# A change to a kernel

A Trainium2 kernel in raw Bass. Each change is traced through the code before it is run; then its result is given, and at the end why.

## The inputs

From the reference program:

~~~python
D_MODEL = 2048
BATCH = 1
SEQ = 256
DEPTH = 2
DEC_BATCH = 8
DEC_SEQ = 1
PAST_LEN = 1024
PAGE_SIZE = 128
CONV_CH = 1024
CONV_WIDTH = 31
CONV_STATE = CONV_WIDTH - 1
MLA_HEADS = 8
QK_NOPE = 128
QK_ROPE = 64
V_DIM = 128
MLA_WIDTH = MLA_HEADS * V_DIM
Q_LORA = 512
KV_LORA = 256
MLA_SCALE = (QK_NOPE + QK_ROPE) ** -0.5
ROPE_BASE = 10000.0
Q_BLOCK = 128
MIX_WIDTH = CONV_CH + MLA_WIDTH
IN_SPLITS = (CONV_CH, CONV_CH, CONV_CH, Q_LORA, KV_LORA, QK_ROPE, MLA_WIDTH)
IN_COLS = 3 * CONV_CH + Q_LORA + KV_LORA + QK_ROPE + MLA_WIDTH
N_MEM = 256
MEM_HEADS = 4
MEM_HEAD_DIM = 128
MEM_WIDTH = MEM_HEADS * MEM_HEAD_DIM
MEM_SCALE = MEM_HEAD_DIM ** -0.5
EPS = 1e-6
kernel_name = "hymba_conformer_mla_memxattn_step"
~~~

The reference program's inputs, by name, type and shape:

~~~text
x_prompt: float32 [1, 256, 2048]
x_sample: float32 [8, 1, 2048]
mem_prompt: float32 [1, 256, 2048]
cache_kv_latent: float32 [80, 2, 128, 256]
cache_k_rope: float32 [80, 2, 128, 64]
state_conv: float32 [8, 2, 30, 1024]
cache_mem_k: float32 [8, 2, 256, 4, 128]
cache_mem_v: float32 [8, 2, 256, 4, 128]
page_table: int32 [8, 8]
norm_mix_pre: float32 [2, 2048]
w_in: float32 [2, 2048, 4928]
conv_w: float32 [2, 31, 1024]
conv_b: float32 [2, 1024]
conv_ln_g: float32 [2, 1024]
conv_ln_b: float32 [2, 1024]
q_norm_g: float32 [2, 512]
w_uq: float32 [2, 512, 8, 192]
kv_norm_g: float32 [2, 256]
w_uk: float32 [2, 256, 8, 128]
w_uv: float32 [2, 256, 8, 128]
w_out: float32 [2, 2048, 2048]
norm_mix_post: float32 [2, 2048]
norm_x_pre: float32 [2, 2048]
norm_mem: float32 [2, 2048]
w_xq: float32 [2, 2048, 4, 128]
w_mk: float32 [2, 2048, 4, 128]
w_mv: float32 [2, 2048, 4, 128]
w_xo: float32 [2, 4, 128, 2048]
norm_x_post: float32 [2, 2048]
~~~

## The kernel

This version passes the check below. Parts that the changes do not touch are left out, as marked.

~~~python
import numpy as np
import concourse.bass as bass
from concourse import mybir
F32 = mybir.dt.float32
F32R = mybir.dt.float32r
I32 = mybir.dt.int32
ALU = mybir.AluOpType
ACT = mybir.ActivationFunctionType
AX = mybir.AxisListType.X
ds = bass.ds
P = 128
D = 2048
KC = D // P
TP = 256
NB = 8
T = TP + NB
# ... lines 17 to 31 left out
COL_KV = COL_Q + QL
COL_KPE = COL_KV + KVL
COL_GM = COL_KPE + DR
G_MIX, G_POST, G_XPRE, G_MEM, G_XPOST, C_B, LN_G, LN_B, G_Q, G_KV = 0, 16, 32, 48, 64, 80, 88, 96, 104, 108
NPAR = 110
NU = 72
NG = 84
U_KPE, U_HEAD, U_MK, U_OUT, U_MV, U_XQ, U_XO = 6, 8, 40, 44, 60, 64, 68
NST = 2
CHAIN_LAYER = 339
class Count:
    def __init__(self, nc, name, n, first=0):
        self.sem, self.n, self.first = nc.alloc_semaphore(name), n, first
    def at(self, l, k):
        return l * self.n + (k + self.first)
class Chain:
    def __init__(self, nc, eng, name, n):
        self.eng, self.sem, self.n, self.k, self.l = eng, nc.alloc_semaphore(name), n, 0, 0
    def step(self, ins):
        ins.then_inc(self.sem, 1)
        self.k += 1
        return self.k
    def wait(self, k=None):
        self.eng.wait_ge(self.sem, self.l * self.n + (self.k if k is None else k))
NP = NB // 2
PR = 32 + NB
QUADS, NCH = NB // 4, 8
PP = 2
KEYS = PP * PAGE
def build(nc, A, O):
    def sb(name, shape, dt=F32):
        return nc.alloc_sbuf_tensor(name, shape, dt)
    xT = sb("xT", [P, KC, T])
    whi = sb("whi", [P, 2, D], F32R)
    wlo = sb("wlo", [P, 2, D], F32R)
    stage = sb("stage", [P, NST, D])
    ident = sb("ident", [P, P])
    ones = sb("ones", [P, P])
    fold = sb("fold", [P, P])
    epsv = sb("epsv", [P, 1])
    cosT = sb("cosT", [P, T])
    sinT = sb("sinT", [P, T])
    cmask = sb("cmask", [P, 384])
    dmask = sb("dmask", [P, QUADS * NB])
    ptab = sb("ptab", [1, NB * NPAGE], I32)
    parall = sb("parall", [P, L, NPAR])
    lnh = sb("lnh", [P, 16])
    cwall = sb("cwall", [P, L, CC * CW])
    stdS = sb("stdS", [P, T])
    rs = sb("rs", [P, T])
    sqs = sb("sqs", [P, T])
    rowq = sb("rowq", [P, 8])
    rowr = sb("rowr", [P, 8])
    kvT = sb("kvT", [P, 2, T])
    kpeT = sb("kpeT", [P, T])
    cnew = sb("cnew", [NB, KVL])
    kpn = sb("kpn", [NB, DR])
    QLt = sb("QLt", [P, 2, NB, H])
    QPt = sb("QPt", [P, NB, H])
    OL = sb("OL", [P, 2, H, NB])
    SGD = sb("SGD", [P, H, NB])
    UT = sb("UT", [P, CC, CS + NB])
    uext = sb("uext", [P, CS + T])
    sm = sb("sm", [P, 16])
    smD = sb("smD", [P, 2, 8])
    ABYTES = KC * T * 4
    BASE = (nc.sbuf_base + 31) // 32 * 32
    def at(name, shape, off, dt=F32):
        n = int(np.prod(shape[1:])) * 4
        assert BASE + off + n <= nc.sbuf_usable_end, (name, BASE + off + n - nc.sbuf_usable_end)
        return nc.alloc_sbuf_tensor_at(name, shape, dt, offset=BASE + off)
    A0, A1, B0, B1, W = 0, ABYTES, 2 * ABYTES, 3 * ABYTES, 4 * ABYTES
    M = W + 42016
    HALF = ABYTES // 2
    Ahi = at("Ahi", [P, KC, T], A0, F32R)
    Alo = at("Alo", [P, KC, T], A1, F32R)
    Bhi = at("Bhi", [P, KC, T], B0, F32R)
    Blo = at("Blo", [P, KC, T], B1, F32R)
    xN = at("xN", [P, 2, D], B0)
    xsN = at("xsN", [NB, D], B1)
    memN = [at(f"memN{t}", [P, D], M + 4 * D * t) for t in range(2)]
    diag = at("diag", [P, T], W + 40960)
    junk = nc.alloc_sbuf_tensor_at("junk", [P, D], mybir.dt.bfloat16, offset=BASE + W)
    junkM = nc.alloc_sbuf_tensor_at("junkM", [P, D], mybir.dt.bfloat16, offset=BASE + B0 + HALF + 2 * T * 4)
    prow = at("prow", [NPAR, L, P], B1 + 8192)
    cwN = [at(f"cwN{e}", [CW, CONV_CH], W + (20096, 33888)[e]) for e in range(L)]
    yR = [at(f"yR{t}", [P, D], (M, A0 + 4096)[t]) for t in range(2)]
    ysN = at("ysN", [NB, D], A0 + 16384)
    convY = at("convY", [P, CC, T], B0)
    sgc = at("sgc", [P, CC, T], B1)
    sqq = at("sqq", [P, 6, T], B0 + HALF)
    kvO = at("kvO", [P, 2, KVL], B0 + HALF + 6 * T * 4)
    ctxN = at("ctxN", [120, 2, CONV_CH], B1 + HALF)
    convctx = at("convctx", [P, CC, NB, CS], W)
    wuqN = at("wuqN", [P, 4, 2, DN], W + 7680)
    wuqR = at("wuqR", [P, 4, 2 * DR], W + 11776)
    wuk = at("wuk", [P, 2, 2, DN], W + 13824)
    qT = at("qT", [P, 4, T], W + 15872)
    a2 = at("a2", [P, T], W + 20096)
    tb = at("tb", [P, T], W + 21152)
    acc = [at(f"acc{e}", [P, TP], W + 22208 + 1024 * e) for e in range(2)]
    tg = at("tg", [P, T], W + 25376)
    g2 = at("g2", [P, T], W + 26432)
    sg = at("sg", [P, T], W + 27488)
    mf = at("mf", [P, TP], W + 40992)
    qnS = at("qnS", [P, T], W + 28672)
    qpr = at("qpr", [P, T], W + 29728)
    qsw = at("qsw", [P, T], W + 30784)
    kvS = at("kvS", [P, 512], W + 31840)
    sS = at("sS", [P, 384], W + 33888)
    pTS = at("pTS", [P, 384], W + 35424)
    wukT = [at(f"wukT{g}", [P, 256], o) for g, o in enumerate((W + 36960, W + 24256, B1 + 15 * T * 4, B0 + 15 * T * 4))]
    qlS = at("qlS", [96 + NB, KVL], W + 36960)
    qn8 = at("qn8", [P, 4, NB], W + 28544)
    kpO = at("kpO", [P, 2, DR], W + 29184)
    wuv = at("wuv", [P, 2, 2, DV], W + 38496)
    CPO = ((W, W + 4096), (W + 10240, W + 14336), (M, M + 8704))
    KRO = (W + 8192, W + 18432, M + 4096)
    cp = [[at(f"cp{e}_{pp}", [P, 4, KVL], CPO[e][pp]) for pp in range(PP)] for e in range(3)]
    kr = [at(f"kr{e}", [P, PP, 4, DR], KRO[e]) for e in range(3)]
    KT = at("KT", [P, 2, 4, KEYS], W + 30336)
    KTr = at("KTr", [P, 2, KEYS], W + 38528)
    sD = at("sD", [P, KEYS + NB], W + 40960)
    dred = at("dred", [P, CC, NB], W + 40576)
    wuvD = [at(f"wuvD{c}", [P, H * DV], CPO[2][c]) for c in range(2)]
    mfd = at("mfd", [P, H, NB], W + 34496)
    uT = at("uT", [CS + NB, CONV_CH], W + 20480)
    lnS = [at(f"lnS{c}", [P, T], W + 20480 + 1056 * c) for c in range(CC)]
    lnq = [at(f"lnq{e}", [P, 4, T], W + (24704, 20480)[e]) for e in range(2)]
    mkT = at("mkT", [P, MH, NM], M + 12800)
    pD = at("pD", [P, KEYS + P], M + 6144)
    oR = at("oR", [P, KVL], M + 7680)
    yg = at("yg", [P, KC, T], W)
    HFX = [at(f"HFX{e}", [P, CC, T], (B0, B1)[e]) for e in range(2)]
    rsx = at("rsx", [P, T], W + 24320)
    sqt = at("sqt", [P, 4, T], W + 21120)
    ssq = at("ssq", [P, T], W + 25344)
    mvN = at("mvN", [P, 2, MH, MD], W + 29440)
    mvT = at("mvT", [P, 2, NM], W + 33536)
    mkN = at("mkN", [P, 2, 2, MD], W + 35584)
    qX = at("qX", [P, MH, T], W + 16896)
    R = 96 + NB
    KTO = (W + 21120, W + 25216, M + 4096, M + 8192, A0, A0 + 4096, A0 + 8192, A0 + 12288)
    Kt = [at(f"Kt{b}", [P, 2, MH * MD], KTO[b]) for b in range(NB)]
    KTs = [at(f"KTs{e}", [P, MH, NM], A0 + 16384 + 4096 * e) for e in range(2)]
    sX = [at(f"sX{e}", [P, 2, NM], A0 + 24576 + 2048 * e) for e in range(2)]
    pX = [at(f"pX{e}", [P, 2, TP], A0 + 28672 + 2048 * e) for e in range(2)]
    Vt = [at(f"Vt{b}", [P, 2, MH * MD], (B0, B1)[b // 3] + MH * T * 4 + 4096 * (b % 3)) for b in range(6)]
    Vt += [at("Vt6", [P, 2, MH * MD], M), Kt[4]]
    qm = at("qm", [P, MH, NB, NB], W)
    pm = at("pm", [P, 2, MH, NB, NB], W + 4352)
    dX = at("dX", [R, NM], W + 8192)
    doX = at("doX", [R, MD], W + 9216)
    XOhi = at("XOhi", [P, MH, T], B0, F32R)
    XOlo = at("XOlo", [P, MH, T], B1, F32R)
    def bank(name):
        return nc.alloc_psum_tensor(name, [P, 512], F32)
    U = [bank("U0"), bank("U1")]
    ST = bank("ST")
    HAB = nc.alloc_psum_tensor("HAB", [P, 1024], F32)
    HA, HB = HAB[:, 0:512], HAB[:, 512:1024]
    HC, HD, HE = (bank(n) for n in ("HC", "HD", "HE"))
    allbanks = [U[0], U[1], ST, HA, HB, HC, HD, HE]
    def S(name):
        return nc.alloc_semaphore(name)
    credited = []
    def C(name, n, first=1, natural=False):
# ... lines 199 to 213 left out
    mem_sq, mem_scl, taps_mm, taps_ev = S("mem_sq"), S("mem_scl"), S("taps_mm"), S("taps_ev")
# ... lines 215 to 234 left out
    pT_mm, pT_ev, att_mm, mf_rdy, mhi, mlo = (C(n, H) for n in ("pT_mm", "pT_ev", "att_mm", "mf_rdy", "mhi", "mlo"))
# ... lines 236 to 410 left out
    def _(pool):
# ... lines 412 to 418 left out
        for l in range(L):
# ... lines 420 to 445 left out
            for i in range(3):
                if i < 2:
                    wait_apart(pool, unit_done.sem, unit_done.at(l, U_HEAD + 2 + 2 * i))
                    pool.dma_start(memN[i][:, :], A["mem_prompt"].rearrange("a (t p) d -> p (a t) d", p=P)[:, i, :]
# ... lines 450 to 502 left out
    def _(pe):
# ... lines 504 to 549 left out
        for l in range(L):
# ... lines 551 to 796 left out
            def memory_columns(r):
# ... lines 798 to 801 left out
                for c in range(2):
                    k = 2 * r + c
                    for t in range(2):
                        o = c * NM + t * P
                        last = tr(U[r % 2][:, o:o + P], memN[t][:, k * P:(k + 1) * P], ident[:, :])
# ... lines 807 to 1120 left out
    def _(act):
        A_ = nc.scalar.activation
        def copy(out, in_, scale=1.0):
            return A_(out, in_, ACT.Copy, scale=scale)
# ... lines 1125 to 1138 left out
        def row_squares(t):
# ... lines 1140 to 1147 left out
            A_(junk[0:r, :], src, ACT.Square, accum_out=rowq[0:r, t:t + 1]).then_inc(row_sq, 1)
        def root(stat_k, l, n, scale):
            act.wait_ge(stat.sem, stat_k)
            act.wait_ge(rsq.sem, n)
            A_(stdS[:, :], ST[:, 0:T], ACT.Sqrt, scale=scale, bias=epsv[:, 0:1]).then_inc(std.sem, 1)
        def scaled_root(l, r, scale):
            act.wait_ge(sv_rdy.sem, sv_rdy.at(l, r))
            A_(stdS[:, :], stdS[:, :], ACT.Sqrt, scale=scale, bias=epsv[:, 0:1]).then_inc(std.sem, 1)
# ... lines 1156 to 1159 left out
        for l in range(L):
            def hi(u, par2, part=None, half=None, ll=l, first=None):
# ... lines 1162 to 1165 left out
                if half is not None:
                    w = slice(half * D // 2, (half + 1) * D // 2)
# ... lines 1168 to 1209 left out
            else:
                for q in range(4):
                    act.wait_ge(x_upd.sem, x_upd.at(l, q - 3))
                    raw_upper(0, q, Ahi, G_MIX, par)
                    A_(yg[:, 4 * q:4 * q + 4, :], xT[:, 4 * q:4 * q + 4, :], ACT.Square).then_inc(sq_rdy.sem, 1)
                    if q == 1:
                        hi(1, 1)
            for j in range(6):
# ... lines 1218 to 1226 left out
                A_(sqq[:, j, :], U[j % 2][:, 0:T], ACT.Square).then_inc(u_evac.sem, 2 if j == 5 else 1)
                if l == 0 and j == 0:
                    row_squares(2)
                    act.wait_ge(row_sq, 3)
                    A_(rowq[:, 4:7], rowq[:, 0:3], ACT.Sqrt, scale=1.0 / D, bias=epsv[:, 0:1]).then_inc(row_sq, 1)
                if l == 0 and j == 1:
                    act.wait_ge(stat.sem, stat.at(0, 1))
                    copy(rsx[:, :], ST[:, 0:T]).then_inc(std.sem, 1)
                if l and j == 0:
                    partial(l, 1)
                    root(stat.at(l, 1), l, rsq.at(l, 0), 1.0 / (32 * D))
                if j == 2:
                    scaled_root(l, 1, 1.0 / KVL)
                if j == 4:
                    act.wait_ge(kvt_mm.sem, kvt_mm.at(l, 1))
                    copy(kvO[:, :, :].rearrange("p t r -> p (t r)"), HE[:, :]).then_inc(kvt_ev.sem, 1)
            step(6, 6)
            normed_upper(0)
            hi(8, 8)
            partial(l, 2)
            normed_upper(1)
            step(7, 7)
            copy(tg[:, :], HE[:, 0:T]).then_inc(u_evac.sem, 1)
            normed_upper(2)
            normed_upper(3)
            hi(9, 9)
            act.wait_ge(kvt_mm.sem, kvt_mm.at(l, 2))
            copy(qpr[:, :], HE[:, 0:T])
            for r in range(4):
                ins = copy(qsw[32 * (r ^ 1):32 * (r ^ 1) + 32, :], HE[32 * r:32 * r + 32, 0:T])
            ins.then_inc(kvt_ev.sem, 1)
            def up_copies(h):
                act.wait_ge(wkT_mm.sem, wkT_mm.at(l, h + 1))
                if h % 4 == 0:
                    act.wait_ge(ql_mm.sem, ql_mm.at(l, h // 2))
                elif h == 3:
                    act.wait_ge(st_lat, l * 64 + 16)
                copy(wukT[h % 4][:, :], HD[:, 0:256]).then_inc(wkT_ev.sem, 1)
                if h % 2 == 0:
                    act.wait_ge(qp_mm.sem, qp_mm.at(l, h // 2 + 1))
                    copy(qpr[:, :], HB[:, 0:T])
                    for r in range(4):
                        ins = copy(qsw[32 * (r ^ 1):32 * (r ^ 1) + 32, :], HB[32 * r:32 * r + 32, 0:T])
                    ins.then_inc(qp_ev.sem, 1)
                act.wait_ge(qn_mm.sem, qn_mm.at(l, h + 1))
                copy(qn8[:, h % 4, :], HA[:, TP:T])
                copy(qnS[:, :], HA[:, 0:T]).then_inc(qn_ev.sem, 1)
                act.wait_ge(kv_mm.sem, kv_mm.at(l, h + 1))
                copy(kvS[:, :], HC[:, :]).then_inc(kv_ev.sem, 1)
            def glu_halves(u, h, n):
                if n == 0:
                    act.wait_ge(glu.sem, glu.at(l, h))
                    copy(a2[:, :], U[0][:, 0:T], 0.5).then_inc(u_evac.sem, 1)
                else:
                    A_(tb[:, :], U[1][:, 0:T], ACT.Tanh, scale=0.5).then_inc(u_evac.sem, 1)
            def gate_halves(h, n):
                if n == 0:
                    act.wait_ge(sgm_done.sem, sgm_done.at(l, h))
                else:
                    act.wait_ge(sgc_done.sem, sgc_done.at(l, h + 1))
                A_(tg[:, :], U[n][:, 0:T], ACT.Tanh, scale=0.5)
                copy(g2[:, :], U[n][:, 0:T], 0.5).then_inc(u_evac.sem, 1)
            def head_exps(h):
                act.wait_ge(m_rdy.sem, m_rdy.at(l, 2 * h + 1))
                A_(sS[:, 0:P], sS[:, 0:P], ACT.Exp, scale=SCALE, bias=sm[:, 2:3], accum_out=sm[:, 4:5])
                A_(sS[:, P:384], sS[:, P:384], ACT.Exp, scale=SCALE, bias=sm[:, 3:4], accum_out=sm[:, 5:6]
                   ).then_inc(ex_rdy.sem, 1)
            def head_norms(h):
                act.wait_ge(m_rdy.sem, m_rdy.at(l, 2 * h + 2))
                copy(sS[:, 0:P], sS[:, 0:P], sm[:, 6:7])
                copy(sS[:, P:384], sS[:, P:384], sm[:, 7:8]).then_inc(p_rdy.sem, 1)
            def turn_copies(h):
                act.wait_ge(pT_mm.sem, pT_mm.at(l, h + 1))
                copy(pTS[:, :], HE[:, 0:384]).then_inc(pT_ev.sem, 1)
            def head_upper(h):
                act.wait_ge(mf_rdy.sem, mf_rdy.at(l, h + 1))
                act.wait_ge(st_lat, l * 64 + 16)
                copy(Bhi[:, h + CC, 0:TP], mf[:, :]).then_inc(mhi.sem, 1)
            step(U_HEAD, 0)
            hi(U_HEAD + 2, 0)
            glu_halves(U_HEAD, 0, 0)
            scaled_root(l, 2, 1.0 / (32 * QL))
            for q in range(4):
                act.wait_ge(ctx_mm.sem, ctx_mm.at(l, q + 1))
# ... lines 1311 to 1325 stand in the diff
            hi(U_HEAD + 3, 1)
            glu_halves(U_HEAD + 1, 0, 1)
            for h in range(H - 1):
                u = U_HEAD + 2 + 4 * h
                step(u, 0)
                hi(u + 2, 0)
                glu_halves(u, h + 1, 0)
                up_copies(h)
                if l == 0:
                    memory_squares(h)
                step(u + 1, 1)
                hi(u + 3, 1)
                glu_halves(u + 1, h + 1, 1)
                head_exps(h)
                head_norms(h)
                step(u + 2, 2)
                hi(u + 4, 0)
                gate_halves(h, 0)
                turn_copies(h)
                step(u + 3, 3)
                hi(u + 5, 1)
                gate_halves(h, 1)
                head_upper(h)
            def kt_evac(n, k):
                if k == 0:
                    act.wait_ge(ds_mm.sem, ds_mm.at(l, n))
                act.wait_ge(kt_mm.sem, kt_mm.at(l, 5 * n + k + 1))
                bk = kt_bank(n, k)
                if k < 4:
                    ins = copy(KT[:, k // 2, :, (k % 2) * P:(k % 2 + 1) * P], bk[:, :].rearrange("p (j n) -> p j n", n=P))
                else:
                    ins = copy(KTr[:, :, :], bk[:, :].rearrange("p (a n) -> p a n", n=KEYS))
                ins.then_inc(kt_act.sem, 1)
            def d_exp(n):
                e, g = n % 2, n % 4
                act.wait_ge(dm_rdy.sem, dm_rdy.at(l, n + 1))
                act.wait_ge(dpT_mm.sem, dpT_mm.at(l, n))
                ins = A_(sD[:, 0:KEYS], HC[:, 0:KEYS], ACT.Exp, scale=SCALE, bias=smD[:, e, 2:3], accum_out=smD[:, e, 3:4])
                if g == 0:
                    ins = A_(sD[:, KEYS:KEYS + NB], sD[:, KEYS:KEYS + NB], ACT.Exp, scale=SCALE, bias=smD[:, e, 2:3],
                             accum_out=smD[:, e, 4:5])
                ins.then_inc(dex.sem, 1)
            def d_alpha(n):
                if n % 4:
                    e = n % 2
                    A_(smD[:, e, 5:6], smD[:, 1 - e, 6:7], ACT.Exp, scale=SCALE, bias=smD[:, e, 2:3])
            def mem_upper(r):
                act.wait_ge(mn_mm.sem, mn_mm.at(l, r + 1))
                for c in range(2):
                    k = 2 * r + c
                    A_(Ahi[:, k, 0:NM], U[r % 2][:, c * NM:(c + 1) * NM], ACT.Copy,
                       scale=par[:, G_MEM + k:G_MEM + k + 1]).then_inc(mn_hi.sem, 1)
            def ln_scale(c):
                A_(lnS[c][:, :], convY[:, c, :], ACT.Tanh, scale=lnh[:, c:c + 1], bias=lnh[:, 8 + c:9 + c])
                A_(convY[:, c, :], convY[:, c, :], ACT.Identity, scale=lnh[:, c:c + 1], bias=lnh[:, 8 + c:9 + c]
                   ).then_inc(ln_act.sem, 1)
            def ln_upper(c):
                act.wait_ge(ln_f.sem, ln_f.at(l, c + 1))
                copy(Bhi[:, c, :], lnS[c][:, :]).then_inc(ln_hi.sem, 1)
            def mk_unit(s):
                step(U_MK + s, s)
                copy(mkT[:, s, :], U[s % 2][:, 0:NM]).then_inc(u_evac.sem, 1)
            def new_columns(q):
                act.wait_ge(ut_mm.sem, ut_mm.at(l, q + 1))
                copy(uT[:, 512 * q:512 * (q + 1)], (ST, HB)[q][0:CS + NB, :]).then_inc(ut_ev.sem, 1)
            def squares(half):
                if half == 0:
                    act.wait_ge(yc_rdy.sem, yc_rdy.at(l, 1))
                else:
                    act.wait_ge(st_conv, l * 32 + 32)
                A_(lnq[half][:, :, :], convY[:, 4 * half:4 * half + 4, :], ACT.Square).then_inc(ycsq.sem, 1)
            up_copies(H - 1)
            step(U_MK - 2, 0)
            hi(U_MK, 0)
            gate_halves(H - 1, 0)
            head_exps(H - 1)
            act.wait_ge(conv_done.sem, conv_done.at(l, H))
            new_columns(0)
            new_columns(1)
            head_norms(H - 1)
# ... lines 1406 to 1499 left out
            def root_table(n):
                act.wait_ge(std.sem, std.at(l, n))
                A_(sm[:, 12:13], epsv[:, 0:1], ACT.Sqrt)
# ... lines 1503 to 1505 left out
            def block_out(half, m, gain):
# ... lines 1507 to 1509 left out
                if m == 15:
                    A_(sqt[:, 3, :], bk, ACT.Square).then_inc(sq_last.sem, 1)
                    copy(yg[:, m, :], bk, par[:, gain + m:gain + m + 1]).then_inc(u_evac.sem, 1)
                else:
                    copy(yg[:, m, :], bk, par[:, gain + m:gain + m + 1])
                    A_(sqt[:, m % 4, :], bk, ACT.Square).then_inc(u_evac.sem, 1)
# ... lines 1516 to 1530 left out
            root(stat.at(l, 6), l, rsq.at(l, 4), 1.0 / D)
            for s in range(4):
# ... lines 1533 to 1542 left out
                A_(yg[:, 4 * s:4 * s + 4, :], xT[:, 4 * s:4 * s + 4, :], ACT.Square).then_inc(sq_rdy.sem, 1)
# ... lines 1544 to 1547 left out
            def x_probs(h):
# ... lines 1549 to 1551 left out
                for t in range(2):
                    ins = A_(sX[h % 2][:, t, :], (HA, HB)[h % 2][:, t * NM:(t + 1) * NM], ACT.Exp, scale=MSCALE,
                             bias=sm[:, 2 + t:3 + t], accum_out=sm[:, 4 + t:5 + t])
# ... lines 1555 to 1563 left out
            for h in range(MH):
# ... lines 1565 to 1569 left out
                if h == 0:
                    root(stat.at(l, 7), l, rsq.at(l, 5), 1.0 / (32 * D))
# ... lines 1572 to 1598 left out
            A_(dX[:, :], ST[0:R, 0:NM], ACT.Exp, scale=MSCALE, bias=sm[0:R, 8:9], accum_out=sm[0:R, 9:10]
# ... lines 1600 to 1622 left out
            if l < L - 1:
                root(stat.at(l, 8), l, rsq.at(l, 6), 1.0 / D)
        act.wait_ge(stat.sem, stat.at(L - 1, 8))
        act.wait_ge(rsq.sem, rsq.at(L - 1, 6))
        A_(stdS[:, 0:2 + NB], ST[:, 0:2 + NB], ACT.Sqrt, scale=1.0 / D, bias=epsv[:, 0:1]).then_inc(std.sem, 1)
# ... lines 1628 to 1631 left out
    def _(dve):
# ... lines 1633 to 1636 left out
        V.memset(rowq[:, :], 1.0)
# ... lines 1638 to 1646 left out
        for l in range(L):
# ... lines 1648 to 1710 left out
            for j in range(6):
# ... lines 1712 to 1714 left out
                if l == 0 and j == 0:
                    dve.wait_ge(row_sq, 4)
                    V.reciprocal(rowr[:, 0:3], rowq[:, 4:7]).then_inc(row_r, 1)
# ... lines 1718 to 1763 left out
            def memory_rows(t):
                if l == 0 and t == 0:
                    dve.wait_ge(mem_sq, 3)
                    V.reciprocal(rowr[:, 0:2], rowq[:, 4:6]).then_inc(row_r, 1)
                    dve.wait_ge(row_r, 2)
                dve.wait_ge(mem_row, 32 * l + 32)
                ins = V.tensor_scalar(memN[t][:, :], memN[t][:, :], rowr[:, t:t + 1], None, ALU.mult)
# ... lines 1771 to 2089 left out
            V.tensor_tensor(wlo[:, 0, 0:D // 2], stage[:, 0, 0:D // 2], whi[:, 0, 0:D // 2].bitcast(F32), ALU.subtract
                            ).then_inc(mfd_lo.sem, 1)
            dve.wait_ge(split_hi.sem, split_hi.at(l, U_OUT + 3))
            V.tensor_tensor(wlo[:, 0, D // 2:D], stage[:, 0, D // 2:D], whi[:, 0, D // 2:D].bitcast(F32), ALU.subtract
# ... lines 2094 to 2234 left out
_OUTS = [("yp", (1, TP, D)), ("ys", (NB, 1, D)), ("latp", (1, L, TP, KVL)), ("kpep", (1, L, TP, DR)),
# ... lines 2236 to 2268 left out
~~~

## The check

Each version is built for the chip and then run in the instruction-level simulator with its race detector on. The run must end, and the outputs must be finite and agree with the reference within bounds. A version can fail by a data race, a semaphore race, a deadlock, NaN or inf, wrong values, a read of memory that it has not written, or a refusal by the build. The simulator fills memory that was never written with NaN and refuses most reads of bytes that still belong to an earlier tile.

## Change 1, to the kernel above

~~~diff
--- before.py
+++ after.py
@@ -1311,15 +1311,15 @@
                 copy(convctx[:, 2 * q:2 * q + 2, :, :].rearrange("p c b s -> p (c b s)"),
                      (HA, HB, HC, HD)[q][:, 0:480]).then_inc(ctx_ev.sem, 1)
             def memory_squares(h):
-                if h == 1:
+                if h == 2:
                     act.wait_ge(row_sq, 4)
                     act.wait_ge(stat.sem, stat.at(0, 3))
                     act.wait_ge(mem_row, 32)
-                if h == 2:
+                if h == 3:
                     act.wait_ge(mem_sq, 1)
-                if h in (1, 2):
-                    A_(junkM[:, :], memN[h - 1][:, :], ACT.Square, accum_out=rowq[:, h - 1:h]).then_inc(mem_sq, 1)
-                if h == 3:
+                if h in (2, 3):
+                    A_(junkM[:, :], memN[h - 2][:, :], ACT.Square, accum_out=rowq[:, h - 2:h - 1]).then_inc(mem_sq, 1)
+                if h == 4:
                     act.wait_ge(mem_sq, 2)
                     A_(rowq[:, 4:6], rowq[:, 0:2], ACT.Sqrt, scale=1.0 / D, bias=epsv[:, 0:1]).then_inc(mem_sq, 1)
             step(U_HEAD + 1, 1)
~~~

### Trace

1. The diff has one hunk, in `memory_squares(h)`. The three-semaphore wait and the first Square move from h=1 to h=2. `wait_ge(mem_sq, 1)` and the second Square move from h=2 to h=3. The Sqrt into `rowq[:, 4:6]` moves from h=3 to h=4. The indices become `memN[h - 2]` and `rowq[:, h - 2:h - 1]`. Buffers are `junkM`, `memN`, `rowq` and `epsv`; semaphores are `mem_sq`, `row_sq`, `stat`, `mem_row`. No shape changes.

2. Trips. `for h in range(H - 1)` with eight heads gives h=0..6, and the call is made for l=0. Trip 2 reads `memN[0]` and writes `rowq[:, 0:1]`, giving mem_sq 1. Trip 3 reads `memN[1]` and writes `rowq[:, 1:2]`, giving 2. Trip 4 gives 3. All three increments survive, so `dve.wait_ge(mem_sq, 3)` can be met by count. The same columns and the same rows are produced.

3. Are the inputs still ordered? The waits `row_sq` 4, `stat.at(0, 3)` and `mem_row` 32 still precede the first Square. Moving later cannot make `memN` less loaded. `memN` lies at M and M+8192, and its DVE scaling waits for mem_sq 3. That closes the input side.

4. Could the later Sqrt deadlock? ACT now gives mem_sq 3 in trip 4, before `head_exps(4)`. DVE waits for it in `memory_rows(0)`. If that call stands before DVE's `m_rdy` for head 3, ACT would block in `head_exps(3)`. The call site is left out, so this stays unproved.

5. Where does the scratch output go? `junkM` is bf16 [P, 2048], 4096 bytes, at `B0 + HALF + 2 * T * 4`. T=264, so one column of `Bhi` is 1056 bytes and HALF=16*264*4/2=8448 bytes, which is column 8. `junkM` starts at 8448+2112=10560, column 10, and ends at 14656, inside column 13. It therefore covers `Bhi` columns 10, 11, 12 and most of 13.

6. Who writes those columns in the loop? `head_upper(h)` does `copy(Bhi[:, h + CC, 0:TP], mf[:, :])`, with CC=8. Trip 0 writes column 8, trip 1 column 9, trip 2 column 10, trip 3 column 11. Within a trip, `memory_squares(h)` stands before `head_upper(h)`.

7. Old order: the last Square was in trip 2, before `head_upper(2)`, so column 10 was written after the scratch. New order: the Square of trip 2 is likewise safe, since only columns 8 and 9 are filled. The Square of trip 3 comes after `head_upper(2)`. It writes 4096 bytes from the start of column 10, over all 1024 bytes of head 2's upper half. Nothing printed rewrites column 10; `head_upper(3)` goes to column 11.

8. Is that overwrite also unordered with a reader? `mhi` is incremented by `head_upper(2)`, and its partner count `mlo` marks the lower half, which must subtract the rounded upper half in column 10 from `mf`. The line is left out, but the split has the form of the printed `wlo` line: source minus `whi`. Its read can begin only after mhi 3. Between `head_upper(2)` and the trip-3 Square, ACT waits in `step(u, 0)`, on `glu.at(l, 4)`, and in `up_copies(3)` on `wkT_mm`, `st_lat`, `qn_mm` and `kv_mm`. The added `mem_sq` 1 is ACT's own count.

9. Does any of these cover DVE's read? No `mlo` wait is printed. The glu count 4 concerns head 3's glu, whose halves were made in trip 2, the second at `glu_halves(u + 1, 3, 1)`, before `head_upper(2)`. That need not follow the lower-half read. The rest are PE or DMA counts; a hidden transitive path through PE cannot be excluded. The Trainium skill states that engines run in parallel and are ordered only by semaphores, so ACT queue order gives DVE's read no protection.

10. `sqq` covers columns 8 to 13; its last Square is at j=5, and the wait on `stat.at(0, 3)` still stands between it and the first scratch write. `kvO` begins at column 14 (14784 bytes), beyond 14656. `wukT[3]` is at column 15 of B0. None meets the new write.

11. Weighing. The damage to `Bhi` column 10 is certain: squares of memory rows replace head 2's upper half before the output projection. The detector comes sooner if DVE's lower-half read, or the earlier copy, is not ordered with the Square, and the printed waits show no order. The forecast is a data race on `Bhi` column 10 against `junkM`.

Verdict before the run: it fails with a data race (chance of passing: 4 in 100).

### Result

The version failed with a data race.

~~~text
RaceCondition: Single-core race (core 0)
WRITE(junkM_59) without proper synchronization with prior op READ(Bhi_51) which is DVE instruction #254, but this WRITE is only synchronized with DVE instructions through #253.
Prior Instruction I-15553 : DVE TensorTensor wait:S[mhi]>=4 out=[dt.float32r@Blo_52_set+2640:[[4224, 128], [1, 256]]] in=[dt.float32@mf_83_set:[[256, 128], [1, 256]], dt.float32@Bhi_51_set+2640:[[4224, 128], [1, 256]]] op=AluOpType.subtract  update:S[mlo]++1
Current Instruction I-13315 : ACT Activation wait:S[mem_sq]>=1 out=[dt.bfloat16@junkM_59_set:[[2048, 128], [1, 2048]], dt.float32@rowq_set+1:[[8, 128], [1, 1]]] in=[dt.float32@memN1_56_set:[[2048, 128], [1, 2048]], 0, 1, 0] func=ActivationFunctionType.Square  update:S[mem_sq]++1
~~~

## Trying a fix

Steps 7 to 9 found it: the `WRITE(junkM_59)` is the trip-3 Square, waiting on `mem_sq` 1; the unprotected `READ(Bhi_51)` at element 2640, column 10, is DVE #254, head 2's lower-half subtraction. The scratch must leave column 10.

~~~diff
--- before.py
+++ after.py
@@ -113,5 +113,5 @@
     diag = at("diag", [P, T], W + 40960)
     junk = nc.alloc_sbuf_tensor_at("junk", [P, D], mybir.dt.bfloat16, offset=BASE + W)
-    junkM = nc.alloc_sbuf_tensor_at("junkM", [P, D], mybir.dt.bfloat16, offset=BASE + B0 + HALF + 2 * T * 4)
+    junkM = nc.alloc_sbuf_tensor_at("junkM", [P, D], mybir.dt.bfloat16, offset=BASE + B0 + HALF + 3 * T * 4)
     prow = at("prow", [NPAR, L, P], B1 + 8192)
     cwN = [at(f"cwN{e}", [CW, CONV_CH], W + (20096, 33888)[e]) for e in range(L)]
~~~

The scratch now spans bytes 11616 to 15712: it starts at column 11, which `head_upper(3)` fills only after the last Square, and ends before `wukT[3]` at 15840. It newly overlaps `kvO` from 14784. `head_upper(0)` already made ACT wait for `st_lat` 16, the same wait that guards the later overwrites of `kvO`, so its store has likely ended. The left-out place of `memory_rows(0)` could still deadlock against the later Sqrt. A pass is more likely than not. Chance of passing: 77 in 100.

The patched version passed the check.

The run confirms that with `junkM` starting one column later the whole change passes, the later Sqrt included, so the feared deadlock does not arise. The patch cures the fault: the overlap with head 2's column is gone, and no order was added or part of the change given up. That the wait on `st_lat` covers the store of `kvO` rests on left-out lines; the run reports no race there. The patched version was not run on a chip.

## Why change 1 failed

A scratch tile may lie over columns of `Bhi` only if its writes come before those columns are filled, with a wait or an explicit drain ordering the fills behind them, or after their last use has been waited for. In the passing kernel the last Square stood in trip 2, ahead of `head_upper(2)` in ACT's own queue. The rule comes from the code and the message. A chip would likely be harmed: even with the read finished first, the Square destroys the upper half, which the output projection likely still needs (not run).

The trace in hindsight. Steps 6, 7 and 9 decided it. Step 8 is false in "only after mhi 3": the message shows the wait at 4, and `C` has `first=1`, so `at(0, 3)` is 4. The byte sums in steps 5 and 10 recount correctly. The lower-half read was inferred from the printed `wlo` form, its line being left out; the message confirms it and settles step 9's doubt about a hidden path. Steps 8 and 9 pass over `hi(u + 2, 0)`, whose waits, like those of `step`, stand in left-out lines; the message shows that neither orders the Square behind DVE #254. Step 4's deadlock doubt rested on left-out lines; the patched version keeps the later trips and ends.

To carry over. When a scratch write aliased onto a buffer filled one column per trip is moved to a later trip, compute which columns it covers and check that none has been filled by then and that a wait or an explicit drain orders the later fills behind it, or else that a wait or an explicit drain orders the scratch write behind the fill and every read of it and that the filled values are no longer needed.
